# A change to a kernel

A Trainium2 kernel in raw Bass. Each change is traced through the code before it is run; then its result is given, and at the end why.

## The inputs

From the reference program:

~~~python
D_MODEL = 1024
BATCH = 1
SEQ = 512
DEPTH = 2
ATT_WIDTH = D_MODEL // 2
ATT_DIM = 64
ATT_HEADS = ATT_WIDTH // ATT_DIM
ATT_KV_HEADS = 2
KV_WIDTH = ATT_KV_HEADS * ATT_DIM
ROPE_DIM = ATT_DIM // 4
ROPE_THETA = 500000.0
CMP_BLOCK = 32
CMP_STRIDE = 16
SEL_BLOCK = 64
SEL_TOPK = 16
WINDOW = 512
Q_BLOCK = 128
FORCE_BONUS = 1.0e4
M_WIDTH = D_MODEL - ATT_WIDTH
M_HEADS = 4
M_DIM = M_WIDTH // M_HEADS
M_CHUNK = 64
M_CONV = 4
D_FF = ((8 * D_MODEL // 3 + 127) // 128) * 128
FFN_CONV = 3
RMS_EPS = 1e-6
IN_SIZES = (ATT_WIDTH, KV_WIDTH, KV_WIDTH, KV_WIDTH, KV_WIDTH, KV_WIDTH, KV_WIDTH,
            3 * ATT_HEADS, 2 * M_WIDTH, M_WIDTH, 2 * M_HEADS, M_WIDTH)
IN_COLS = sum(IN_SIZES)
kernel_name = 'hybrid_nsa_mlstm_convffn_adaln'
_drawn_inputs = setup_inputs
def setup_inputs(seed: int = 0) -> dict:
    key = jax.random.key(seed)
    ks = jax.random.split(key, 24)
    n = jax.random.normal
    L_ = DEPTH
    x = n(ks[0], (BATCH, SEQ, D_MODEL), jnp.float32)
    c = n(ks[1], (BATCH, D_MODEL), jnp.float32)
    offset = jax.random.randint(ks[2], (BATCH, 1), 0, 4096, dtype=jnp.int32)
    positions = offset + jnp.arange(SEQ, dtype=jnp.int32)[None, :]
    f_bias = jnp.linspace(3.0, 6.0, M_HEADS, dtype=jnp.float32)[None, :] + 0.1 * n(ks[3], (L_, M_HEADS))
    i_bias = 0.1 * n(ks[4], (L_, M_HEADS))
    return {
        'x': x,
        'c': c,
        'positions': positions,
        'norm1_g': 1.0 + 0.05 * n(ks[5], (L_, D_MODEL)),
        'norm2_g': 1.0 + 0.05 * n(ks[6], (L_, D_MODEL)),
        'ada_w': n(ks[7], (L_, D_MODEL, 6 * D_MODEL)) * (0.5 * D_MODEL ** -0.5),
        'ada_b': 0.02 * n(ks[8], (L_, 6 * D_MODEL)),
        'w_in': n(ks[9], (L_, D_MODEL, IN_COLS)) * D_MODEL ** -0.5,
        'cmp_pos': 0.1 * n(ks[10], (L_, 2, CMP_BLOCK, ATT_DIM)),
        'cmp_w1': n(ks[11], (L_, 2, CMP_BLOCK * ATT_DIM, ATT_DIM)) * (CMP_BLOCK * ATT_DIM) ** -0.5,
        'cmp_w2': n(ks[12], (L_, 2, ATT_DIM, ATT_DIM)) * ATT_DIM ** -0.5,
        'att_norm_g': 1.0 + 0.05 * n(ks[13], (L_, ATT_WIDTH)),
        'm_conv_w': n(ks[14], (L_, M_CONV, 2 * M_WIDTH)) * M_CONV ** -0.5,
        'm_conv_b': 0.02 * n(ks[15], (L_, 2 * M_WIDTH)),
        'm_gate_b': jnp.concatenate([i_bias, f_bias], axis=-1),
        'm_norm_g': 1.0 + 0.05 * n(ks[16], (L_, M_WIDTH)),
        'w_out': n(ks[17], (L_, D_MODEL, D_MODEL)) * D_MODEL ** -0.5,
        'ffn_up': n(ks[18], (L_, D_MODEL, 2 * D_FF)) * D_MODEL ** -0.5,
        'ffn_conv_w': n(ks[19], (L_, FFN_CONV, D_FF)) * FFN_CONV ** -0.5,
        'ffn_conv_b': 0.02 * n(ks[20], (L_, D_FF)),
        'ffn_down': n(ks[21], (L_, D_FF, D_MODEL)) * D_FF ** -0.5,
        'final_g': 1.0 + 0.05 * n(ks[22], (D_MODEL,)),
    }
def setup_inputs(seed=0):
    import zlib
    import numpy as np
    out = dict(_drawn_inputs(seed))
    spreads = {}
    factors = {'norm2_g': 2.8, 'att_norm_g': 3.295, 'm_conv_b': 8.0, 'm_norm_g': 3.756, 'ffn_conv_b': 8.0}
    for name, (base, spread) in spreads.items():
        noise = np.random.default_rng([zlib.crc32(name.encode()), seed]).standard_normal(out[name].shape)
        drawn = base * np.exp(spread * noise) if base else spread * noise
        out[name] = __import__('jax').numpy.asarray(drawn.astype(out[name].dtype))
    for name, factor in factors.items():
        out[name] = (out[name] * factor).astype(out[name].dtype)
    return out
~~~

## The kernel

This version passes the check below. Parts that the changes do not touch are left out, as marked.

~~~python
from contextlib import ExitStack
import numpy as np
import concourse.bass as bass
from concourse import mybir
dt = mybir.dt
F32, F32R, BF16 = dt.float32, dt.float32r, dt.bfloat16
ALU = mybir.AluOpType
ACT = mybir.ActivationFunctionType
AX = mybir.AxisListType
P = 128
D = 1024
T = 512
L = 2
KD = D // P
TT = T // P
F = 2816
KF = F // P
NH, DH, NG = 8, 64, 2
R = NH // NG
MH, MD = 4, 128
MC, FC = 4, 3
HALF = 8
CB, CS = 32, 16
# ... lines 24 to 33 left out
PARS = [("ada_b", 48), ("norm1_g", KD), ("norm2_g", KD), ("m_conv_w", 4 * KD), ("cmp_pos", CB),
        ("ffn_conv_b", KF), ("m_conv_b", KD), ("ffn_conv_w", 3 * KF), ("att_norm_g", KD // 2),
# ... lines 36 to 38 left out
U_QKV, U_MV, U_MO, U_MQK, U_OUT, U_UP, U_DOWN, UNITS = 0, 6, 8, 10, 14, 18, 40, 52
SLOT = 2048
RAW, HI = 3, 2
AUNITS = 24
ARING = 4
EARLY = 8
DOWN_K = [(0, 8), (8, 15), (15, 22)]
BODY = 6
LOOPED = KF // BODY * BODY
CREDIT = 2
PB = 5
NJ = 16
J_K, J_X = 8, 12
T_BANK = (4, 5, 7, 6)
# ... lines 53 to 58 stand in the diff
          att_norm_g, m_conv_w, m_conv_b, m_gate_b, m_norm_g, w_out, ffn_up, ffn_conv_w,
          ffn_conv_b, ffn_down, final_g, out):
    ctx = ExitStack()
    with ctx:
        cursor = [16512]
        def place(name, shape, dtype=F32, at=None):
            size = int(np.prod(shape[1:])) * (2 if dtype == BF16 else 4)
            if at is None:
                at = cursor[0]
                cursor[0] += (size + 31) // 32 * 32
            return nc.alloc_sbuf_tensor_at(name, shape, dtype, offset=at)
        xT = place("xT", [P, KD, T])
# ... lines 71 to 73 left out
        w_raw = place("w_raw", [P, RAW, SLOT])
        w_lo = place("w_lo", [P, RAW, SLOT], F32R, at=raw_at)
        w_hi = place("w_hi", [P, HI, SLOT], F32R)
# ... lines 77 to 79 left out
        asum = place("asum", [P, 2, T], at=hm_at)
# ... lines 81 to 85 left out
        ones = place("ones", [P, P])
        eps = place("eps", [P, 1])
        par_all = place("par_all", [P, 4, P])
        par = place("par", [P, NPAR])
        cact = place("cact", [P, KD])
# ... lines 91 to 95 left out
        gate_b = place("gate_b", [MH, L, 2])
        ada_at = cursor[0]
        a_raw = place("a_raw", [P, 2, SLOT])
        union = cursor[0]
        hid_hi = place("hid_hi", [P, KF, T], F32R)
        hid_lo = place("hid_lo", [P, KF, T], F32R)
# ... lines 102 to 105 left out
            def place(self, name, shape, dtype=F32):
                size = (int(np.prod(shape[1:])) * 4 + 31) // 32 * 32
                t = place(name, shape, dtype, at=self.at)
                self.at += size
                assert self.at <= self.stop, (name, self.at - self.stop)
                return t
        mix = Region(union, end)
        tok_at = mix.at
        tok = mix.place("tok", [P, NJ, TT, P])
        qk = place("qk", [P, NJ, T], F32R, at=tok_at)
        mw = place("mw", [P, 3, T], at=tok_at)
        mws = place("mws", [P, 2, W_ALL], at=tok_at + 3 * T * 4)
        v_sw = mix.place("v_sw", [P, TT, 2, NG, DH + 1])
        v_m = mix.place("v_m", [P, TT, MH, MD + 1])
        mixt_at = mix.at
        mixt = mix.place("mixt", [P, TT, D])
        a_mix = place("a_mix", [P, 2, SLOT], at=mixt_at)
        a_slot = [a_raw[:, 0, :], a_raw[:, 1, :], a_mix[:, 0, :], a_mix[:, 1, :]]
        mqk_at = mix.at
        mqk = mix.place("mqk", [P, 2 * MH, T])
        xab = place("xab", [P, 4, 2, CS // 2 * NCP], at=mqk_at)
        w1 = place("w1", [P, 2, CB // 2, DH], at=mqk_at + 8192)
        arow = mix.place("arow", [MH, T])
        late = mix.at
        pt = mix.place("pt", [P, 2, 2, T])
# ... lines 131 to 136 stand in the diff
        pos_i = place("pos_i", [P, TT], dt.int32, at=late + 4096)
        ang = place("ang", [P, TT, HALF], at=late + 4096 + 64)
        angn = place("angn", [P, TT, HALF], at=late + 4096 + 64 + 128)
        posf = place("posf", [P, TT], at=late + 4096 + 64 + 256)
        invf = place("invf", [P, HALF], at=late + 4096 + 64 + 288)
        over = place("over", [P, TT, HALF], at=late + 4096 + 64 + 320)
        att = Region(ada_at, union)
        ib, fb, fe, brow = (att.place(n, [MH, T]) for n in ("ib", "fb", "fe", "brow"))
# ... lines 145 to 162 left out
        ssq2 = att.place("ssq2", [P, TT, NH + MH])
        sqj = att.place("sqj", [P, MD])
        ffn = Region(ada_at, union)
        fy = ffn.place("fy", [P, 2, T])
        ft = ffn.place("ft", [P, 2, T])
        psum = ctx.enter_context(nc.psum_tensor("psum", [P, 8, T], F32))
        bank = [psum[:, i, :] for i in range(8)]
        def sem(name):
# ... lines 171 to 176 stand in the diff
        s_const, s_ang, s_sin = sem("s_const"), sem("s_ang"), sem("s_sin")
        s_prT, s_pall, s_cact, s_xT = sem("s_prT"), sem("s_pall"), sem("s_cact"), sem("s_xT")
        s_hi, s_lo, s_used = sem("s_hi"), sem("s_lo"), sem("s_used")
        s_aused, s_mod = sem("s_aused"), sem("s_mod")
        s_sqa, s_sql, s_ss, s_rt = sem("s_sqa"), sem("s_sql"), sem("s_ss"), sem("s_rt")
        s_hm, s_hhi, s_hlo = sem("s_hm"), sem("s_hhi"), sem("s_hlo")
        s_proj = sem("s_proj")
        s_qev, s_pev, s_mvev, s_moev = (sem(n) for n in ("s_qev", "s_pev", "s_mvev", "s_moev"))
        s_vone = sem("s_vone")
        s_cv1, s_cv2, s_cv3 = sem("s_cv1"), sem("s_cv2"), sem("s_cv3")
        s_rope = sem("s_rope")
        s_ift, s_ib, s_ln, s_rows, s_col, s_acol = (sem(n) for n in
                                                    ("s_ift", "s_ib", "s_ln", "s_rows", "s_col", "s_acol"))
        s_tp, s_thi, s_tev = sem("s_tp"), sem("s_thi"), sem("s_tev")
        s_hid, s_hids, s_cmp, s_cmpev = sem("s_hid"), sem("s_hids"), sem("s_cmp"), sem("s_cmpev")
        s_cS, s_csub, s_cexp, s_cT, s_cTev, s_cO, s_cev = (sem(n) for n in (
            "s_cS", "s_csub", "s_cexp", "s_cT", "s_cTev", "s_cO", "s_cev"))
        s_gat = sem("s_gat")
        s_S, s_nm, s_ST, s_exp, s_PV = (sem(n) for n in ("s_S", "s_nm", "s_ST", "s_exp", "s_PV"))
        s_nr, s_nrow = sem("s_nr"), sem("s_nrow")
        s_gated, s_comb, s_asq = sem("s_gated"), sem("s_comb"), sem("s_asq")
        s_mS, s_mW, s_mWS = sem("s_mS"), sem("s_mW"), sem("s_mWS")
        s_mO, s_mev = sem("s_mO"), sem("s_mev")
        s_rt2, s_rh, s_mixa, s_mixm = sem("s_rt2"), sem("s_rh"), sem("s_mixa"), sem("s_mixm")
        s_mT, s_mhi, s_mlo = sem("s_mT"), sem("s_mhi"), sem("s_mlo")
        s_xu = sem("s_xu")
        s_y1, s_y2, s_z, s_fv, s_fhi, s_flo = (sem(n) for n in (
            "s_y1", "s_y2", "s_z", "s_fv", "s_fhi", "s_flo"))
        s_fin, s_yT, s_yev = sem("s_fin"), sem("s_yT"), sem("s_yev")
# ... lines 206 to 214 left out
        def unit_used(eng, l, u):
            eng.wait_ge(s_used, l * UNITS + (u + 1 + CREDIT))
# ... lines 217 to 233 left out
        loads, where, tile_rows = [], {}, []
        for i, tile in enumerate(tiles):
            row = 0
            for name, src in tile:
                loads.append((i, row, src))
                where[name] = i * P + row
                row += src.shape[0]
            assert row <= P
            tile_rows.append(row)
        CROW, FROW = where["c"], where["final_g"]
        step_of = {name: n for name, n in PARS}
        step_of["ffn_conv_w"] = where["ffn_conv_w1"] - where["ffn_conv_w"]
        @block.sync
        def _(sp):
            for t in range(TT):
# ... lines 249 to 255 stand in the diff
            def slot(u, k, n):
                return w_raw[:, u % RAW, 0:k * n].rearrange("p (k n) -> p k n", k=k)
            def load_rows(l, u, w, col, n):
                half = (u % 2) * 4
                src = w.rearrange("l (k p) n -> l p k n", p=P)
                for i in range(2):
                    yield (slot(u, 4, n)[:, 2 * i:2 * i + 2, :],
                           src[l, :, half + 2 * i:half + 2 * i + 2, col:col + n])
            def load_cols(l, u, w, col, k0, k1):
                src = w.rearrange("l (k p) n -> l p k n", p=P)
# ... lines 266 to 277 stand in the diff
                elif u < 6:
                    half = (u % 2) * 4
                    src = w_in.rearrange("l (k p) n -> l p k n", p=P)
                    dst = slot(u, 4, 288)
                    load(l, u, [(dst[:, :, 0:280], src[l, :, half:half + 4, 1024:1304]),
                                (dst[:, :, 280:288], src[l, :, half:half + 4, C_IF:C_IF + 8])])
                elif u < U_MQK:
                    load(l, u, load_rows(l, u, w_in, C_MV if u < U_MO else C_MO, 512))
                else:
                    load(l, u, load_cols(l, u, w_in, C_MQK + (u - U_MQK) * 256, 0, KD))
            def load_up(l, u, j):
                src = ffn_up.rearrange("l (k p) n -> l p k n", p=P)
                dst = w_raw[:, u % RAW, :].rearrange("p (k n) -> p k n", k=KD)
# ... lines 291 to 308 stand in the diff
                for u in range(RAW, U_OUT):
                    load_w_in(l, u)
# ... lines 311 to 317 stand in the diff
                with sp.Fori(0, LOOPED // BODY) as i:
                    for s in range(BODY):
                        u = U_UP + s
                        sp.wait_ge(s_used, l * UNITS + i * BODY + (slot_need(u) + CREDIT))
                        src = ffn_up.rearrange("l (k p) n -> l p k n", p=P)
                        dst = w_raw[:, u % RAW, :].rearrange("p (k n) -> p k n", k=KD)
                        for side in range(2):
                            sp.dma_start(dst[:, :, side * P:(side + 1) * P],
                                         src[l, :, :, bass.ds(i * (BODY * P) + (s * P + side * F), P)])\
# ... lines 327 to 335 stand in the diff
                             otok[:, :, c8 * P:(c8 + 1) * P]).then_inc(s_out, 16)
            sp.wait_ge(s_out, 16 * KD)
        @block.gpsimd
        def _(pool):
            g = nc.gpsimd
            g.memset(ident[:], 0.0)
            g.memset(identb[:], 0.0)
            g.memset(tri[:], 0.0)
            g.memset(triT[:], 0.0)
            g.memset(ones[:], 1.0)
# ... lines 346 to 358 left out
            pool.drain().then_inc(s_flo, CREDIT)
            def low(l, u, i=0):
                pool.wait_ge(s_hi, l * UNITS + i * BODY + (u + 1))
                g.tensor_tensor(w_lo[:, u % RAW, :], w_raw[:, u % RAW, :],
                                w_hi[:, u % HI, :].bitcast(F32), ALU.subtract).then_inc(s_lo, 1)
            def low_part(l, u, n):
                pool.wait_ge(s_hi, l * UNITS + u + 1)
                g.tensor_tensor(w_lo[:, u % RAW, 0:n], w_raw[:, u % RAW, 0:n],
                                w_hi[:, u % HI, 0:n].bitcast(F32), ALU.subtract).then_inc(s_lo, 1)
            def square(first, norm, c8):
                pool.wait_ge(s_xu, first + c8 + 1)
                if c8 == 0:
                    pool.wait_ge(s_ss, norm)
                    g.tensor_tensor(hm[:, 2, :], xT[:, 0, :], xT[:, 0, :], ALU.mult)
                else:
                    g.tensor_tensor(rstd[:], xT[:, c8, :], xT[:, c8, :], ALU.mult)
# ... lines 375 to 382 left out
            with pool.Fori(0, L) as l:
                low(l, 0)
                pool.wait_ge(s_ss, 2 * l + 1)
# ... lines 386 to 418 left out
                def hidden_low(l, f, i, idx):
                    pool.wait_ge(s_fhi, l * KF + i * BODY + (f + 1))
# ... lines 421 to 423 left out
                with pool.Fori(0, LOOPED // BODY) as i:
# ... lines 425 to 427 left out
                for f in range(LOOPED, KF):
# ... lines 429 to 434 left out
                    hidden_low(l, f, 0, f)
                for q in range(4):
                    for d in range(3 * q + 2, min(3 * q + 5, UNITS - U_DOWN)):
                        k0, k1 = DOWN_K[d % 3]
                        low_part(l, U_DOWN + d, (k1 - k0) * 256)
                    for c8 in (2 * q, 2 * q + 1):
                        if c8 < KD - 2:
                            square(2 * KD + 2 * KD * l, 2 * l + 2, c8)
# ... lines 443 to 455 stand in the diff
                    s.activation(sin[:, :, i, :], ang[:], ACT.Sin)
                act.wait_ge(s_ang, 2)
                for i in range(2):
                    last = s.activation(cos[:, :, i, :], angn[:], ACT.Sin)
# ... lines 460 to 468 stand in the diff
            def high(l, u, i=0, n=SLOT):
                r = u % RAW
                before = u // RAW
                per = (UNITS + RAW - 1 - r) // RAW
                act.wait_ge(s_w[r], l * (32 * per) + i * (32 * BODY // RAW) + 32 * (before + 1))
                act.wait_ge(s_used, l * UNITS + i * BODY + (u - 1 + CREDIT))
                s.activation(w_hi[:, u % HI, 0:n], w_raw[:, r, 0:n], ACT.Copy).then_inc(s_hi, 1)
            def width(u):
# ... lines 477 to 479 left out
                    k0, k1 = DOWN_K[(u - U_DOWN) % 3]
                    return (k1 - k0) * 256
                return SLOT
            def norm_root(norm):
                act.wait_ge(s_ss, norm + 1)
                s.activation(rstd[:], bank[7], ACT.Sqrt, bias=eps[:, 0:1], scale=1.0 / D).then_inc(s_rt, 1)
            def norm_high(chunks, shift):
                for c8 in range(KD):
# ... lines 488 to 500 stand in the diff
                def conv_silu(c8):
                    act.wait_ge(s_cv2, l * 2 * MH + c8 + 1)
                    s.activation(mqk[:, c8, :], mqk[:, c8, :], ACT.Silu).then_inc(s_cv3, 1)
                def high_of(j, scale):
                    act.wait_ge(s_tp, l * NJ + (j - J_K + 4 if j >= J_K else j + 8) + 1)
                    b = T_BANK[(j - J_K + 4 if j >= J_K else j + 8) % 4]
                    s.activation(qk[:, j, :], bank[b], ACT.Copy, scale=scale).then_inc(s_thi, 1)
                for u in range(U_OUT):
# ... lines 509 to 513 left out
                    if u == U_MQK + 3:
                        act.wait_ge(s_col, l + 1)
                        cols = bank[6][:, 0:2 * TT * MH].rearrange("p (i t h) -> p i t h", i=2, t=TT)
                        s.activation(acol[:, 0], cols[:, 0], ACT.Copy)
                        s.activation(acol[:, 1], cols[:, 1], ACT.Exp, scale=-1.0).then_inc(s_acol, 1)
                    high(l, u + 2, n=width(u + 2))
                    if u == 1:
                        for t in range(TT):
                            projected(act, l, 0, t)
                            s.activation(tok[:, 0:NH, t, :].rearrange("p h (s d) -> p h s d", s=2),
                                         bank[t].rearrange("p (h s d) -> p h s d", h=NH, s=1)
                                         .broadcast_to([P, NH, 2, DH]), ACT.Copy).then_inc(s_qev, 1)
# ... lines 526 to 533 left out
                    if u == U_MQK:
                        act.wait_ge(s_hid, l + 1)
                        hid_ps = bank[4][0:DH, 0:4 * NCP].rearrange("p (i g n) -> p i g n", i=2, g=NG)
                        s.activation(hidk[:, :, 0:NC], hid_ps[:, 0, :, 0:NC], ACT.Silu)
                        for gr in range(NG):
                            last = s.activation(hidv[:, gr, :, 0:NC],
                                                hid_ps[:, 1, gr:gr + 1, 0:NC].broadcast_to([DH, 4, NC]), ACT.Silu)
                        last.then_inc(s_hids, 1)
                    if u == U_MQK + 1:
# ... lines 543 to 547 left out
                        s.activation(fe[:], fe[:], ACT.Ln, bias=ones[0:MH, 0:1]).then_inc(s_ln, 1)
# ... lines 549 to 553 left out
                def max_rows(g):
                    act.wait_ge(s_nr, l * 2 + g + 1)
                    s.activation(nrow[:, g, :], bank[6][0:8, :], ACT.Copy).then_inc(s_nrow, 1)
# ... lines 557 to 587 left out
                for c8 in range(KD):
                    act.wait_ge(s_mT, l * KD + c8 + 1)
                    s.activation(h_hi[:, c8, :], bank[c8 % 4], ACT.Copy,
# ... lines 591 to 593 left out
                last_squares(KD + 2 * KD * l, 2 * l + 1)
                norm_root(2 * l + 1)
                high(l, 19)
                norm_high(2 * KD * l + KD, 24)
                def hidden_step(l, f, i, idx):
                    unit_used(act, l, i * BODY + (U_UP + f))
                    a_ps = pair(f % 3)[0]
                    s.activation(fy[:, f % 2, :], a_ps, ACT.Identity,
                                 bias=par[:, bass.ds(idx + FB, 1)],
                                 scale=par[:, bass.ds(idx + FW + 2 * KF, 1)]).then_inc(s_y1, 1)
                    act.wait_ge(s_y2, l * KF + i * BODY + (f + 1))
                    s.activation(fy[:, f % 2, :], fy[:, f % 2, :], ACT.Silu).then_inc(s_z, 1)
                    act.wait_ge(s_fv, l * KF + i * BODY + (f + 1 + CREDIT))
                    s.activation(hid_hi[:, bass.ds(idx, 1), :], ft[:, f % 2:f % 2 + 1, :], ACT.Copy)\
                        .then_inc(s_fhi, 1)
                with act.Fori(0, LOOPED // BODY) as i:
                    for f in range(BODY):
                        high(l, U_UP + 2 + f, i)
                        hidden_step(l, f, i, i * BODY + f)
                for f in range(LOOPED, KF):
                    high(l, U_UP + 2 + f, n=width(U_UP + 2 + f))
# ... lines 615 to 621 stand in the diff
                s.activation(otok[:, :, c8 * P:(c8 + 1) * P],
                             bank[c8 % 4].rearrange("p (t n) -> p t n", t=TT), ACT.Copy).then_inc(s_yev, 1)
        @block.vector
        def _(dve):
            v = nc.vector
            PI = 3.1415925
            C1, C2 = 6.28125, 0.0019350051879882812
            C3 = float(2 * np.pi - C1 - C2)
# ... lines 630 to 636 stand in the diff
            v.tensor_tensor(ang[:], posf[:].unsqueeze(2).broadcast_to([P, TT, HALF]),
                            invf[:].unsqueeze(1).broadcast_to([P, TT, HALF]), ALU.mult)
            dve.drain()
            MAGIC = 12582912.0
            v.tensor_scalar(angn[:], ang[:], float(1 / (2 * np.pi)), MAGIC, ALU.mult, ALU.add)
            dve.drain()
            v.tensor_scalar(angn[:], angn[:], MAGIC, None, ALU.subtract)
            for step in (C1, C2, C3):
# ... lines 645 to 649 left out
            dve.drain().then_inc(s_ang, 1)
            v.tensor_scalar(over[:], angn[:], PI, -float(2 * np.pi), ALU.is_gt, ALU.mult)
            dve.drain()
            v.tensor_tensor(angn[:], angn[:], over[:], ALU.add)
            dve.drain()
            v.tensor_scalar(angn[:], angn[:], PI, -PI, ALU.min, ALU.max)
            dve.drain().then_inc(s_ang, 1)
            dve.wait_ge(s_prT, 1)
# ... lines 658 to 667 stand in the diff
                dve.drain()
                shift = (0, 24)[which]
                for c8 in range(KD + 1):
                    if c8 < KD:
                        if c8 >= 3:
                            dve.wait_ge(s_hlo, chunks + c8 - 2)
                        v.scalar_tensor_tensor(out=hm[:, c8 % 3, :], in0=xT[:, c8, :],
                                               scalar=am[:, which, c8:c8 + 1], in1=rstd[:],
                                               op0=ALU.mult, op1=ALU.mult).then_inc(s_hm, 1)
                    if c8 >= 1:
                        b = c8 - 1
                        dve.wait_ge(s_hhi, chunks + b + 1)
                        v.scalar_tensor_tensor(out=h_lo[:, b, :], in0=hm[:, b % 3, :],
# ... lines 681 to 702 stand in the diff
                        last = v.scalar_tensor_tensor(out=dst, in0=cols[:, kk, :], scalar=cact[:, k:k + 1], in1=dst,
                                                      op0=ALU.mult, op1=ALU.add)
                    if kk == KD // 2 - 1:
                        last.then_inc(s_aused, 1)
                    if k < KD - 1:
# ... lines 708 to 714 stand in the diff
                for name, n in PARS:
# ... lines 716 to 723 stand in the diff
                v.scalar_tensor_tensor(out=am[:, 0, :], in0=mod[:, 8:16], scalar=1.0, in1=par[:, N1:N1 + KD],
                                       op0=ALU.add, op1=ALU.mult)
                dve.drain().then_inc(s_mod, 1)
                norm(l, 2 * l, 2 * KD * l, 0)
                def doubled(j, t, src):
                    return v.tensor_copy(tok[:, j:j + NG, t, :].rearrange("p g (s d) -> p g s d", s=2),
                                         src.rearrange("p (g s d) -> p g s d", g=NG, s=1)
                                         .broadcast_to([P, NG, 2, DH]))
                for j in range(EARLY, 16):
                    ada(l, j)
                for i in range(TT, 3 * TT):
                    group, t = i // TT, i % TT
                    if i == 2 * TT:
                        for j in range(16, 20):
                            ada(l, j)
# ... lines 739 to 767 left out
                for j in range(20, AUNITS):
                    ada(l, j)
# ... lines 770 to 773 left out
                dve.wait_ge(s_ag, l * (AUNITS // 2) + AUNITS // 2)
# ... lines 775 to 790 left out
                for n in range(4):
                    dve.wait_ge(s_tp, l * NJ + n + 1)
                    for half in range(2):
                        p0, p1 = half * DH, (half + 1) * DH
                        src = bank[T_BANK[n]][p0:p1, :].rearrange("p (n c s) -> p n c s", s=2, c=CS // 2)
                        for ab in range(2):
                            col = CP + n // 2 * CS + ab * (CS // 2)
                            last = v.tensor_tensor(
                                xab[p0:p1, n, ab, :].rearrange("p (n c) -> p n c", c=CS // 2), src[:, :, :, half],
# ... lines 800 to 847 left out
                one = ones[0:MH, 0:1].broadcast_to([MH, T])
# ... lines 849 to 960 left out
                x_update(l, 16)
                norm(l, 2 * l + 1, 2 * KD * l + KD, 1)
                def hidden_step(l, f, i, idx):
                    a_ps, v_ps = pair(f % 3)
                    y = fy[:, f % 2, :]
                    dve.wait_ge(s_y1, l * KF + i * BODY + (f + 1))
                    v.scalar_tensor_tensor(out=y[:, 1:T], in0=a_ps[:, 0:T - 1],
                                           scalar=par[:, bass.ds(idx + FW + KF, 1)], in1=y[:, 1:T],
                                           op0=ALU.mult, op1=ALU.add)
                    dve.drain()
                    v.scalar_tensor_tensor(out=y[:, 2:T], in0=a_ps[:, 0:T - 2],
                                           scalar=par[:, bass.ds(idx + FW, 1)], in1=y[:, 2:T],
                                           op0=ALU.mult, op1=ALU.add).then_inc(s_y2, 1)
                    dve.wait_ge(s_z, l * KF + i * BODY + (f + 1))
                    dve.wait_ge(s_flo, l * KF + i * BODY + (f - 1 + CREDIT))
                    v.tensor_tensor(ft[:, f % 2, :], v_ps, y, ALU.mult).then_inc(s_fv, 1)
                with dve.Fori(0, LOOPED // BODY) as i:
                    for f in range(BODY):
# ... lines 979 to 985 stand in the diff
            for c8 in range(KD):
                if c8 >= 3:
                    dve.wait_ge(s_yT, c8 - 2)
                v.scalar_tensor_tensor(out=hm[:, c8 % 3, :], in0=xT[:, c8, :],
                                       scalar=par_all[:, FROW // P, FROW % P + c8:FROW % P + c8 + 1], in1=rstd[:],
                                       op0=ALU.mult, op1=ALU.mult).then_inc(s_fin, 1)
        @block.tensor
        def _(pe):
            m = nc.tensor.matmul
            pe.drain().then_inc(s_used, CREDIT)
            pe.wait_ge(s_const, 1)
            pe.wait_ge(s_par, 16 * len(loads))
            for i in range(4):
                n = tile_rows[i]
                last = nc.tensor.transpose(bank[7][:, i * P:i * P + n], prow[0:n, i, :], ident[0:n, 0:n])
            last.then_inc(s_prT, 1)
            pe.wait_ge(s_x, 16 * TT)
            for c8 in range(KD):
                if c8 >= 6:
                    pe.wait_ge(s_xu, c8 - 5)
                for t in range(TT):
# ... lines 1007 to 1016 stand in the diff
                pe.wait_ge(s_sqa, n + 1)
                m(bank[7], ones[:], hm[:, 2, :], start=True, stop=False)
                for i in range(2):
                    pe.wait_ge(s_sql, 2 * n + 1 + i)
                    last = m(bank[7], ones[:], hm[:, i, :], start=False, stop=(i == 1))
                last.then_inc(s_ss, 1)
            def three(ps, l_hi, l_lo, r_hi, r_lo, first, last):
                m(ps, l_hi, r_hi, start=first, stop=False)
# ... lines 1025 to 1038 left out
            def token_unit(l, u, n, between=None):
                group = u // 2
                pe.wait_ge(s_lo, l * UNITS + u + 1)
                for kk in range(4):
# ... lines 1043 to 1055 left out
                    if kk == 3:
                        last.then_inc(s_used, 1)
                    if between is not None:
                        between(kk)
            def column_unit(u, banks, nk, rhs, first, last, ready=None, between=None):
                for kk in range(nk):
                    if ready is not None:
                        ready(kk)
                    for e in range(2):
                        at = kk * 256 + e * P
                        hi, lo = rhs(kk)
                        ins = three(banks[e], w_hi[:, u % HI, at:at + P], w_lo[:, u % RAW, at:at + P], hi, lo,
                                    first and kk == 0, last and kk == nk - 1)
                    if kk == nk - 1:
                        ins.then_inc(s_used, 1)
                    if between is not None:
# ... lines 1072 to 1081 stand in the diff
                    def between(kk):
                        if (u, kk) in ada_at_step:
                            ada_sums(l, ada_at_step[u, kk])
                    return between
                for u in range(U_MV):
                    token_unit(l, u, 512 if u < 4 else 288, beside_ada(u))
                def transpose_chunk(n):
                    j = (J_X + n, J_K + n - 4, n - 8, n - 8)[n // 4]
# ... lines 1090 to 1216 left out
                for i in range(4):
                    u = U_MQK + i
                    pe.wait_ge(s_lo, l * UNITS + u + 1)
# ... lines 1220 to 1311 left out
                for q in range(4):
                    u = U_OUT + q
                    pe.wait_ge(s_lo, l * UNITS + u + 1)
                    if q == 3:
                        pe.wait_ge(s_xu, KD + 2 * KD * l + 2)
# ... lines 1317 to 1319 left out
                sum_squares(2 * l + 1)
                def up(l, f, i):
                    pe.wait_ge(s_lo, l * UNITS + i * BODY + (U_UP + f + 1))
                    pe.wait_ge(s_fv, l * KF + i * BODY + (f - 2 + CREDIT))
                    for kk in range(KD):
                        if f == 0:
                            pe.wait_ge(s_hlo, l * 2 * KD + KD + kk + 1)
                        for e in range(2):
                            at = kk * 256 + e * P
                            last = three(pair(f % 3)[e], w_hi[:, f % HI, at:at + P], w_lo[:, f % RAW, at:at + P],
                                         h_hi[:, kk, :], h_lo[:, kk, :], kk == 0, kk == KD - 1)
                    last.then_inc(s_used, 1)
                with pe.Fori(0, LOOPED // BODY) as i:
                    for f in range(BODY):
# ... lines 1334 to 1340 stand in the diff
                    if d % 3 == 0:
                        if q < 3:
                            pe.wait_ge(s_fv, l * KF + 20 + q + CREDIT)
                        else:
                            pe.wait_ge(s_xu, 2 * KD + 2 * KD * l + 2)
                    def made(kk):
                        pe.wait_ge(s_flo, l * KF + k0 + kk + 1 + CREDIT)
# ... lines 1348 to 1354 stand in the diff
                    pe.wait_ge(s_yev, c8 - 3)
                for t in range(TT):
                    last = nc.tensor.transpose(bank[c8 % 4][:, t * P:(t + 1) * P],
                                               hm[:, c8 % 3, t * P:(t + 1) * P], ident[:])
                last.then_inc(s_yT, 1)
NAMES = ["x", "c", "positions", "norm1_g", "norm2_g", "ada_w", "ada_b", "w_in", "cmp_pos", "cmp_w1", "cmp_w2",
         "att_norm_g", "m_conv_w", "m_conv_b", "m_gate_b", "m_norm_g", "w_out", "ffn_up", "ffn_conv_w",
         "ffn_conv_b", "ffn_down", "final_g"]
# ... lines 1363 to 1375 left out
~~~

## The check

Each version is built for the chip and then run in the instruction-level simulator with its race detector on. The run must end, and the outputs must be finite and agree with the reference within bounds. A version can fail by a data race, a semaphore race, a deadlock, NaN or inf, wrong values, a read of memory that it has not written, or a refusal by the build. The simulator fills memory that was never written with NaN and refuses most reads of bytes that still belong to an earlier tile.

## Change 1, to the kernel above

~~~diff
--- before.py
+++ after.py
@@ -53,6 +53,7 @@
 NW = NH * TT
 W_OFF = [0, 512, 896, 1152]
 W_ALL = 1280
+NEXT_AT = {18: 0, 20: 1, 21: 2, 22: 3, 23: 4, 25: 5, 27: 6, 29: 7}
 def slot_need(u):
     return u - 2 if u >= RAW else (0, -2, -1)[u]
 def build(nc, x, c, positions, norm1_g, norm2_g, ada_w, ada_b, w_in, cmp_pos, cmp_w1, cmp_w2,
@@ -131,6 +132,10 @@
         rt = place("rt", [P, 2, 14, 2 * TT, HALF], at=late)
         pT = place("pT", [P, TT, 2, P], at=late)
         gif = mix.place("gif", [P, TT, NGATE + 2 * MH])
+        asum0 = place("asum0", [P, 2, T], at=mixt_at - 8256)
+        a_mqk = place("a_mqk", [P, 2, SLOT], at=mqk_at)
+        a_tok = place("a_tok", [P, 2, SLOT], at=tok_at + 16384)
+        a_early = a_slot + [a[:, i, :] for a in (a_mqk, a_tok) for i in range(2)]
         xtok = place("xtok", [P, TT, D], at=tok_at)
         otok = place("otok", [P, TT, D], at=mixt_at)
         prow = place("prow", [P, 4, P], at=late)
@@ -171,6 +176,7 @@
             return ctx.enter_context(nc.semaphore(name))
         s_w = [sem(f"s_w{i}") for i in range(RAW)]
         s_a = [sem(f"s_a{i}") for i in range(ARING)]
+        s_e = [sem(f"s_e{i}") for i in range(EARLY)]
         s_asum, s_ag = sem("s_asum"), sem("s_ag")
         s_cw = sem("s_cw")
         s_x, s_par, s_pos, s_out = sem("s_x"), sem("s_par"), sem("s_pos"), sem("s_out")
@@ -249,7 +255,13 @@
                 sp.dma_start(xtok[:, t, :], x[0, t * P:(t + 1) * P, :]).then_inc(s_x, 16)
             sp.dma_start(gate_b[:], m_gate_b.rearrange("l (t h) -> h l t", t=2),
                          allow_slow_non_contiguous=True).then_inc(s_pos, 16)
+            sp.wait_ge(s_par, 16 * len(loads))
+            for i in range(EARLY):
+                sp.dma_start(a_early[i].rearrange("p (k n) -> p k n", k=KD // 2),
+                             ada_w.rearrange("l (k p) n -> l p k n", p=P)
+                             [0, :, i % 2 * 4:i % 2 * 4 + 4, i // 2 * T:(i // 2 + 1) * T]).then_inc(s_e[i], 16)
             def load(l, u, parts):
+                parts = list(parts)
                 sp.wait_ge(s_used, l * UNITS + slot_need(u) + CREDIT)
                 for dst, src in parts:
                     sp.dma_start(dst, src).then_inc(s_w[u % RAW], 16)
@@ -266,12 +278,17 @@
                 mid = (k1 - k0) // 2
                 for a, b in ((0, mid), (mid, k1 - k0)):
                     yield slot(u, k1 - k0, 256)[:, a:b, :], src[l, :, k0 + a:k0 + b, col:col + 256]
+            def ada_rows(l, j):
+                return ada_w.rearrange("l (k p) n -> l p k n", p=P)[
+                    l, :, j % 2 * 4:j % 2 * 4 + 4, j // 2 * T:(j // 2 + 1) * T]
             def load_ada(l, j):
-                sp.wait_ge(s_aused, l * AUNITS + max(j - ARING + 1, 0) + CREDIT)
-                sp.dma_start(a_slot[j % ARING].rearrange("p (k n) -> p k n", k=KD // 2),
-                             ada_w.rearrange("l (k p) n -> l p k n", p=P)
-                             [l, :, j % 2 * 4:j % 2 * 4 + 4, j // 2 * T:(j // 2 + 1) * T])\
+                sp.wait_ge(s_aused, l * AUNITS + max(j - ARING + 1, EARLY))
+                sp.dma_start(a_slot[j % ARING].rearrange("p (k n) -> p k n", k=KD // 2), ada_rows(l, j))\
                     .then_inc(s_a[j % ARING], 16)
+            def load_next(l, after, i):
+                sp.wait_ge(s_aused, l * AUNITS + (AUNITS + i))
+                sp.dma_start(a_slot[1].rearrange("p (k n) -> p k n", k=KD // 2), ada_rows(after, i))\
+                    .then_inc(s_e[i], 16)
             def load_w_in(l, u):
                 if u < 4:
                     load(l, u, load_rows(l, u, w_in, (u // 2) * 512, 512))
@@ -291,18 +308,11 @@
                 load(l, u, [(dst[:, :, 0:P], src[l, :, :, bass.ds(j * P, P)]),
                             (dst[:, :, P:2 * P], src[l, :, :, bass.ds(j * P + F, P)])])
             with sp.Fori(0, L) as l:
-                load_ada(l, 0)
-                load_ada(l, 1)
-                load_w_in(l, 0)
-                sp.wait_ge(s_used, l * UNITS + CREDIT)
-                for j in range(2, 6):
+                after = sp.snap(L - 1 - l)
+                for u in (1, 2, 0):
+                    load_w_in(l, u)
+                for j in range(EARLY, EARLY + 2):
                     load_ada(l, j)
-                load_w_in(l, 1)
-                load_ada(l, 6)
-                load_ada(l, 7)
-                load_w_in(l, 2)
-                load_ada(l, 8)
-                load_ada(l, 9)
                 for i in range(2):
                     sp.dma_start(w1[:, i, :, :], cmp_w1.rearrange("l i (c p) j -> l p i c j", p=P)[l, :, i])\
                         .then_inc(s_cw, 16)
@@ -311,7 +321,7 @@
                     for j in {3: range(10, 14), 4: range(14, 18), 5: (18, 19), 6: (20, 21), 8: (22, 23)}.get(u, ()):
                         load_ada(l, j)
                     if u == 11:
-                        sp.wait_ge(s_aused, l * AUNITS + AUNITS + CREDIT)
+                        sp.wait_ge(s_aused, l * AUNITS + AUNITS)
                         sp.dma_start(w2[:], cmp_w2.rearrange("l i j d -> l j i d")[l]).then_inc(s_cw, 16)
                 for u in range(U_OUT, U_UP):
                     load(l, u, load_cols(l, u, w_out, (u - U_OUT) * 256, 0, KD))
@@ -327,9 +337,13 @@
                                 .then_inc(s_w[u % RAW], 16)
                 for j in range(LOOPED, KF):
                     load_up(l, U_UP + j, j)
+                    if j in NEXT_AT:
+                        load_next(l, after, NEXT_AT[j])
                 for d in range(UNITS - U_DOWN):
                     u = U_DOWN + d
                     load(l, u, load_cols(l, u, ffn_down, (d // 3) * 256, *DOWN_K[d % 3]))
+                    if KF + d in NEXT_AT:
+                        load_next(l, after, NEXT_AT[KF + d])
             for c8 in range(KD):
                 sp.wait_ge(s_yev, c8 + 1)
                 sp.dma_start(out[0].rearrange("(t p) n -> p t n", p=P)[:, :, c8 * P:(c8 + 1) * P],
@@ -443,13 +457,10 @@
         @block.scalar
         def _(act):
             s = nc.scalar
+            act.dma_start(pos_i[:], positions[0].rearrange("(t p) -> p t", p=P),
+                          allow_slow_non_contiguous=True).then_inc(s_pos, 16)
             for i, row, src in sorted(loads, key=lambda x: -x[0]):
                 act.dma_start(prow[row:row + src.shape[0], i, :], src).then_inc(s_par, 16)
-            act.dma_start(pos_i[:], positions[0].rearrange("(t p) -> p t", p=P),
-                          allow_slow_non_contiguous=True).then_inc(s_pos, 16)
-            act.wait_ge(s_pall, 1)
-            s.activation(cact[:], par_all[:].rearrange("p a b -> p (a b)")[:, CROW:CROW + KD], ACT.Silu)\
-                .then_inc(s_cact, 1)
             def rope_tables():
                 act.wait_ge(s_ang, 1)
                 for i in range(2):
@@ -460,9 +471,11 @@
                 last.then_inc(s_sin, 1)
                 act.wait_ge(s_const, 1)
                 s.activation(identr[:], ident[0:8, :], ACT.Copy)
-            def last_squares(first, norm):
+            def last_squares(first, norm, late=None):
                 for i in range(2):
                     act.wait_ge(s_xu, first + KD - 1 + i)
+                    if late is not None and i == 0:
+                        act.wait_ge(s_ag, late)
                     if i == 0:
                         act.wait_ge(s_ss, norm)
                     s.activation(hm[:, i, :], xT[:, KD - 2 + i, :], ACT.Square).then_inc(s_sql, 1)
@@ -488,13 +501,19 @@
                     act.wait_ge(s_hm, chunks + c8 + 1)
                     s.activation(h_hi[:, c8, :], hm[:, c8 % 3, :], ACT.Identity,
                                  bias=mod[:, shift + c8:shift + c8 + 1]).then_inc(s_hhi, 1)
+            rope_tables()
+            act.wait_ge(s_pall, 1)
+            s.activation(cact[:], par_all[:].rearrange("p a b -> p (a b)")[:, CROW:CROW + KD], ACT.Silu)\
+                .then_inc(s_cact, 1)
+            for c8 in range(KD):
+                act.wait_ge(s_xT, c8 + 1)
+                s.activation(xT[:, c8, :], bank[c8 % 6], ACT.Copy).then_inc(s_xu, 1)
             last_squares(0, 0)
-            rope_tables()
             with act.Fori(0, L) as l:
+                norm_root(2 * l)
                 high(l, 0)
+                norm_high(2 * KD * l, 0)
                 high(l, 1)
-                norm_root(2 * l)
-                norm_high(2 * KD * l, 0)
                 def conv_first(c8):
                     s.activation(mqk[:, c8, :], bank[c8 % 4], ACT.Identity, bias=par[:, MB + c8:MB + c8 + 1],
                                  scale=par[:, MW + 3 * KD + c8:MW + 3 * KD + c8 + 1]).then_inc(s_cv1, 1)
@@ -615,7 +634,7 @@
                     hidden_step(l, f, 0, f)
                 for u in range(U_DOWN + 2, UNITS):
                     high(l, u, n=width(u))
-                last_squares(2 * KD + 2 * KD * l, 2 * l + 2)
+                last_squares(2 * KD + 2 * KD * l, 2 * l + 2, l * (AUNITS // 2) + (AUNITS + EARLY) // 2)
             norm_root(2 * L)
             for c8 in range(KD):
                 act.wait_ge(s_yT, c8 + 1)
@@ -630,7 +649,6 @@
             inv = (np.float32(500000.0) ** (-np.arange(0, 2 * HALF, 2, dtype=np.float32) / np.float32(2 * HALF)))
             for i in range(HALF):
                 v.memset(invf[:, i:i + 1], float(inv[i]))
-            dve.drain().then_inc(s_aused, CREDIT)
             dve.wait_ge(s_pos, 32)
             v.tensor_copy(posf[:], pos_i[:])
             dve.drain().then_inc(s_fv, CREDIT)
@@ -658,10 +676,6 @@
             for i in range(4):
                 last = v.tensor_copy(par_all[:, i, 0:tile_rows[i]], bank[7][:, i * P:i * P + tile_rows[i]])
             last.then_inc(s_pall, 1)
-            for c8 in range(KD):
-                dve.wait_ge(s_xT, c8 + 1)
-                v.tensor_copy(xT[:, c8, :], bank[c8 % 6]).then_inc(s_xu, 1)
-            dve.drain()
             def norm(l, n, chunks, which):
                 dve.wait_ge(s_rt, n + 1)
                 v.reciprocal(rstd[:], rstd[:])
@@ -681,22 +695,21 @@
                                                scalar=mod[:, shift + b:shift + b + 1],
                                                in1=h_hi[:, b, :].bitcast(F32),
                                                op0=ALU.add, op1=ALU.subtract).then_inc(s_hlo, 1)
-            def x_update(l, gate):
+            def x_update(l, gate, ada=None):
                 for q in range(4):
+                    for i in (4, 5) if q == 0 else (5 + q,) if q < 3 else ():
+                        if ada is not None:
+                            ada(l, AUNITS + i)
                     unit_used(dve, l, U_OUT + q if gate == 16 else U_DOWN + 3 * q + 2)
                     for e in range(2):
                         c8 = 2 * q + e
                         ps = (pair((q + 2) % 3) if gate == 16 else pair((q + 1) % 3))[e]
                         v.scalar_tensor_tensor(out=xT[:, c8, :], in0=ps, scalar=mod[:, gate + c8:gate + c8 + 1],
                                                in1=xT[:, c8, :], op0=ALU.mult, op1=ALU.add).then_inc(s_xu, 1)
-            def ada(l, j):
-                g, cols = j // 2, a_slot[j % ARING].rearrange("p (k n) -> p k n", k=KD // 2)
-                if j % 2 == 0:
-                    dve.drain()
-                    dve.wait_ge(*((s_ag, l * (AUNITS // 2) + g - 1) if g >= 2 else (s_ss, 2 * l + 1)))
-                dve.wait_ge(s_a[j % ARING], l * (16 * AUNITS // ARING) + 16 * (j // ARING + 1))
+            def multiply(j, src, sums):
+                cols, dst = src.rearrange("p (k n) -> p k n", k=KD // 2), sums[:, j // 2 % 2, :]
                 for kk in range(KD // 2):
-                    k, dst = j % 2 * (KD // 2) + kk, asum[:, g % 2, :]
+                    k = j % 2 * (KD // 2) + kk
                     if k == 0:
                         last = v.tensor_scalar(dst, cols[:, kk, :], cact[:, k:k + 1], None, ALU.mult)
                     else:
@@ -708,7 +721,22 @@
                         dve.drain()
                     else:
                         dve.drain().then_inc(s_asum, 1)
+            def ada(l, j):
+                if j % 2 == 0:
+                    dve.drain()
+                    dve.wait_ge(s_ag, l * (AUNITS // 2) + j // 2 - 1)
+                if j < AUNITS:
+                    dve.wait_ge(s_a[j % ARING], l * (16 * (AUNITS - EARLY) // ARING) + 16 * ((j - EARLY) // ARING + 1))
+                    multiply(j, a_slot[j % ARING], asum)
+                else:
+                    dve.wait_ge(s_e[j - AUNITS], 16 * l + 32)
+                    multiply(j, a_slot[1], asum)
             dve.wait_ge(s_cact, 1)
+            for j in range(EARLY):
+                if j % 2 == 0 and j >= 4:
+                    dve.wait_ge(s_ag, j // 2 - 1)
+                dve.wait_ge(s_e[j], 16)
+                multiply(j, a_early[j], asum0)
             with dve.Fori(0, L) as l:
                 flat = par_all[:].rearrange("p a b -> p (a b)")
                 at = 0
@@ -716,8 +744,6 @@
                     v.tensor_copy(par[:, at:at + n], flat[:, bass.ds(l * step_of[name] + where[name], n)])
                     at += n
                 dve.drain()
-                for j in range(EARLY):
-                    ada(l, j)
                 dve.wait_ge(s_ag, l * (AUNITS // 2) + EARLY // 2)
                 v.tensor_tensor(mod[:, 0:16], bank[6][:, 0:16], par[:, AB:AB + 16], ALU.add)
                 dve.drain()
@@ -979,7 +1005,8 @@
                         hidden_step(l, f, i, i * BODY + f)
                 for f in range(LOOPED, KF):
                     hidden_step(l, f, 0, f)
-                x_update(l, 40)
+                    ada(l, AUNITS + f - LOOPED)
+                x_update(l, 40, ada)
             dve.wait_ge(s_rt, 2 * L + 1)
             v.reciprocal(rstd[:], rstd[:])
             dve.drain()
@@ -1007,10 +1034,11 @@
                     last = nc.tensor.transpose(bank[c8 % 6][:, t * P:(t + 1) * P],
                                                xtok[:, t, c8 * P:(c8 + 1) * P], ident[:])
                 last.then_inc(s_xT, 1)
-            def ada_sums(l, g):
+            def ada_sums(l, g, src=asum):
                 pe.wait_ge(s_asum, l * (AUNITS // 2) + g + 1)
                 for i in range(4):
-                    last = m(bank[6][:, 4 * g + i:4 * g + i + 1], asum[:, g % 2, i * P:(i + 1) * P], ones[:, 0:1],
+                    at = 4 * (g % (AUNITS // 2)) + i
+                    last = m(bank[6][:, at:at + 1], src[:, g % 2, i * P:(i + 1) * P], ones[:, 0:1],
                              start=True, stop=True)
                 last.then_inc(s_ag, 1)
             def sum_squares(n):
@@ -1072,10 +1100,10 @@
                         between(kk)
             def h_of(k):
                 return h_hi[:, k, :], h_lo[:, k, :]
+            sum_squares(0)
+            for g in range(EARLY // 2):
+                ada_sums(0, g, asum0)
             with pe.Fori(0, L) as l:
-                sum_squares(2 * l)
-                for g in range(EARLY // 2):
-                    ada_sums(l, g)
                 ada_at_step = {(1, 3): 4, (2, 1): 5, (2, 3): 6, (3, 1): 7, (5, 1): 8, (5, 3): 9, (7, 1): 10,
                                (7, 3): 11}
                 def beside_ada(u):
@@ -1334,7 +1362,11 @@
                         up(l, f, i)
                 for f in range(LOOPED, KF):
                     up(l, f, 0)
+                    if f == LOOPED + 2:
+                        ada_sums(l, AUNITS // 2)
                 for d in range(UNITS - U_DOWN):
+                    if d in (1, 5, 8):
+                        ada_sums(l, AUNITS // 2 + {1: 1, 5: 2, 8: 3}[d])
                     u, q = U_DOWN + d, d // 3
                     k0, k1 = DOWN_K[d % 3]
                     pe.wait_ge(s_lo, l * UNITS + u + 1)
@@ -1348,7 +1380,7 @@
                     column_unit(u, pair((q + 1) % 3), k1 - k0,
                                 lambda kk: (hid_hi[:, k0 + kk, :], hid_lo[:, k0 + kk, :]),
                                 d % 3 == 0, d % 3 == 2, made if q == 0 else None)
-            sum_squares(2 * L)
+                sum_squares(2 * l + 2)
             for c8 in range(KD):
                 pe.wait_ge(s_fin, c8 + 1)
                 if c8 >= 4:
~~~

### Trace

1. Hunks in order.
- `NEXT_AT` is a schedule.
- `asum0`, `a_mqk`, `a_tok`, `a_early` are new SBUF aliases, and `s_e[8]` is new.
- SP preloads eight ada units, `load_ada` loses CREDIT, and `load_next` uses `a_slot[1]`. `after` is snapped, units load in order 1, 2, 0, and the `w2` wait changes.
- ACT moves the `pos_i` DMA, the rope tables, `cact` and the xT copies. `last_squares` gains an `s_ag` wait, and `norm_root` comes first.
- DVE loses the credit and the xT copies. `multiply` and `ada` are split, the early loop precedes the Fori, and ada runs inside the FFN.
- PE's `ada_sums` gets a source and a modulo (bank 6). `sum_squares` moves.

2. Do the new aliases stay in bounds? `a_mqk` is 2*2048*4 = 16384 bytes, and `mqk` is 8*512*4 = 16384. `xtok` takes the first 16384 bytes of `tok` (32768), and `a_tok` takes the second half. `v_m` is 4*4*129*4 = 8256, so `asum0` (4096) begins exactly at `v_m`. `prow` and the rope scratch start at `late`, past `arow`. No early buffer overlaps another.

3. Who overwrites the early buffers in layer 0? `w1` lies in `a_mqk`. Its DMA follows `load_ada(l, 8)`, which waits for `s_aused` >= max(5, 8) = 8, so all eight early units are consumed. `tok` and `v_m` values written from projections follow PE units, and PE runs its four early `ada_sums` before any unit.

4. `v_m` also has a ones column (`s_vone`), and seven of those columns fall inside `asum0`. `hid_hi` covers `v_m` in each FFN, so the ones must be rewritten every layer. The pool code after `pool.wait_ge(s_ss, 2 * l + 1)` is left out. If the memset stands directly there, `s_ss` = 1 does not imply that the early sums finished, because PE increments it before `ada_sums(0, g, asum0)`. `low(l, 0)` needs `s_hi` = 1, which waits for unit 0's DMA but not for `s_aused`. This stays open: the memset's place and its waits are not printed.

5. Semaphore counts. `s_aused` gets 8 early, then 16 + 8 = 24 per layer. `load_next(0, after, 0)` waits for 24 = 8+16, i=7 waits for 31, and layer 1 with i=0 waits for 48. In layer 1, `load_ada` 8 waits for 32 = 8+24. Unit 12 waits for 24l+9, so unit 8 has left its slot. The `w2` wait, 24l+24, means all current-layer units are consumed. Every CREDIT removed from the `s_aused` waits has its increment removed too.

6. `s_asum` and `s_ag` get 4 early, then 12 per layer. Group 12 waits for `s_asum` 12l+13, which is 12l+4+8+1. `ada(l, 24)` waits for `s_ag` 12l+11, so group 10, the last user of half 0, is done. `ada(l, 30)` waits for 12l+14, covering group 13. The early loop at j=4 waits for 1 and at j=6 for 2. Loop top waits for 12l+4: in layer 1 that is 16 = 4+12.

7. `s_a`: each slot gets 4 loads a layer, 64, equal to 16*16//4. For j=8 the wait is 64l+16, for j=23 it is 64l+64. `s_e[i]` reaches 16, 32, 48, and the waits are 16, then 16l+32. One DMA is in flight per semaphore.

8. Does the one-slot chain deadlock?
- SP: up 18, next0; up 20, next1 (needs unit 24 consumed, after hidden_step 18); up 21, next2 (after step 19); d0, next3 (after step 20); d1, next4 (after step 21, whose weights were loaded at j=21).
- PE waits for group 12 after up 20, needing units 24 and 25. Both are available without up 21.
- Group 13, before d1, needs unit 27, from next3, issued after d0's load. That load needs only up 19 used.
- At d3, SP needs d0 used and unit 28 consumed, and that waits for group 12. Unit 29 then arrives, and PE reaches d5 needing group 14 (28, 29).
- At d5, SP needs d2 used and unit 29 consumed. Unit 30 runs after x_update q=0.
- At d7, SP needs d4 used and unit 30 consumed. Unit 31 runs after q=1 (d5 used), before PE's wait ahead of d8.
- Pool's squares 0 and 1 stand before low d5. They need q=0, which needs unit 29, loaded at d3. No cycle.

9. FFN memory. `fy` and `ft` take 8192 bytes from `ada_at`, and `a_raw[:, 1]` starts right after. The att tensors there are dead once up 16 is used, through `s_lo` and `s_fv`. `asum` aliases hm 0 and 1. DVE finished norm 2l+1, having waited for every `s_hhi`, and pool's square writes only hm 2. ACT's later write to hm 0 waits for `s_ag` 12l+16, exactly the last group: closed by `act.wait_ge(s_ag, late)`.

10. Bank 6. Next-layer sums write columns 0..15 after `mod[:, 16:48]` was taken upstream. The `first_mm` flag clears bits and leaves data, as the Trainium skill's PSUM page states, so earlier columns survive. DVE reads them at loop top after `s_ag`, and PE's next bank-6 write needs a later DVE `s_asum`. The definition of `pair` is not printed, but `T_BANK` and the bank 6 and 7 uses fit banks 0..5 for it.

11. Moved xT copies. ACT increments `s_xu` after each and PE's reuse waits for `c8 - 5`. ACT waits for `s_pall` first, so bank 7's par copies precede `sum_squares(0)`. DVE reads xT only after `s_rt`. Rope needs `s_ang`, produced before DVE waits for `s_prT`, and `pos_i` is issued without a wait. No startup cycle.

12. Weight order 1, 2, 0 has needs 52l-2, 52l-1 and 52l plus CREDIT, increasing. The last covers the removed explicit wait before `w1`. ACT's `norm_root`, `high(0)`, `norm_high` sequence needs only `s_ss`, the unit 0 load and mod from `s_ag`. `after` is 1 then 0, in range. The second reload is harmless and its sums are waited for.

13. Weighing: counts, ring reuse and the interleaving all close. The riskiest new access is `asum0` over `v_m`. Its PE readers precede every PE-driven `v_m` write, but the ones-column memset is unseen. A data race there is the main alternative. The printed lines point to a pass.

Verdict before the run: it passes the check (chance of passing: 66 in 100).

### Result

The version passed the check.

## Why change 1 passed

A near version failed with a data race:

~~~text
RaceCondition: Single-core race (core 0)
WRITE(asum_57) without proper synchronization with prior op READ(hm_56) which is DVE instruction #84, but this WRITE is only synchronized with DVE instructions through #83.
[cut]
~~~

From that version to this one:

~~~diff
--- before.py
+++ after.py
@@ -54,5 +54,5 @@
 W_OFF = [0, 512, 896, 1152]
 W_ALL = 1280
-NEXT_AT = {1: 4, 3: 5, 5: 6, 7: 7}
+NEXT_AT = {18: 0, 20: 1, 21: 2, 22: 3, 23: 4, 25: 5, 27: 6, 29: 7}
 def slot_need(u):
     return u - 2 if u >= RAW else (0, -2, -1)[u]
@@ -262,4 +262,5 @@
                              [0, :, i % 2 * 4:i % 2 * 4 + 4, i // 2 * T:(i // 2 + 1) * T]).then_inc(s_e[i], 16)
             def load(l, u, parts):
+                parts = list(parts)
                 sp.wait_ge(s_used, l * UNITS + slot_need(u) + CREDIT)
                 for dst, src in parts:
@@ -285,7 +286,7 @@
                 sp.dma_start(a_slot[j % ARING].rearrange("p (k n) -> p k n", k=KD // 2), ada_rows(l, j))\
                     .then_inc(s_a[j % ARING], 16)
-            def load_next(l, i):
+            def load_next(l, after, i):
                 sp.wait_ge(s_aused, l * AUNITS + (AUNITS + i))
-                sp.dma_start(a_slot[1].rearrange("p (k n) -> p k n", k=KD // 2), ada_rows(L - 1 - l, i))\
+                sp.dma_start(a_slot[1].rearrange("p (k n) -> p k n", k=KD // 2), ada_rows(after, i))\
                     .then_inc(s_e[i], 16)
             def load_w_in(l, u):
@@ -308,4 +309,5 @@
                             (dst[:, :, P:2 * P], src[l, :, :, bass.ds(j * P + F, P)])])
             with sp.Fori(0, L) as l:
+                after = sp.snap(L - 1 - l)
                 for u in (1, 2, 0):
                     load_w_in(l, u)
@@ -336,10 +338,11 @@
                 for j in range(LOOPED, KF):
                     load_up(l, U_UP + j, j)
-                    load_next(l, j - LOOPED)
+                    if j in NEXT_AT:
+                        load_next(l, after, NEXT_AT[j])
                 for d in range(UNITS - U_DOWN):
                     u = U_DOWN + d
-                    if d in NEXT_AT:
-                        load_next(l, NEXT_AT[d])
                     load(l, u, load_cols(l, u, ffn_down, (d // 3) * 256, *DOWN_K[d % 3]))
+                    if KF + d in NEXT_AT:
+                        load_next(l, after, NEXT_AT[KF + d])
             for c8 in range(KD):
                 sp.wait_ge(s_yev, c8 + 1)
@@ -721,4 +724,5 @@
             def ada(l, j):
                 if j % 2 == 0:
+                    dve.drain()
                     dve.wait_ge(s_ag, l * (AUNITS // 2) + j // 2 - 1)
                 if j < AUNITS:
~~~

The place that could most easily break is the first `ada(l, j)` after `norm`, on one engine. `asum` stands at `hm_at`, so its halves lie over `hm` 0 and 1. `norm` ends with `scalar_tensor_tensor` reads of `hm[:, b % 3, :]`: b = 6 reads chunk 0 and b = 7 reads chunk 1. Then `ada(l, 8)` writes `asum` half 0. Its waits on `s_ag` and `s_a` prove that PE and a DMA finished, not that DVE's own last reads did.

`dve.drain()` at the top of even `ada` units orders them. The kernel before the change had the same drain in `ada`.

The near version lacked it, and its message matches: WRITE(asum) against READ(hm) of DVE #84, synchronised only through #83. The site is likely `ada(l, 8)`; the message does not name it. In the FFN, drains in `hidden_step` stand between `norm` and `ada(l, 24)`.

The deciding rule comes from the message: program order on DVE does not order a write behind an earlier read. The Trainium skill's VectorE page measures same-engine read-after-write as unsafe. It also says the next op does not start until the pipe empties unless it is not held, and does not measure this write-after-read. Harm on a chip is not run.

The trace in hindsight. The forecast was right, but the trace never examined `ada(l, 8)` straight after `norm` or named `dve.drain()` in `ada`. Its step 9 came nearest, resting on "having waited for every `s_hhi`", which says nothing of DVE's own last reads. What carried the forecast was steps 5 to 8, whose counts recompute.

False: step 9, "pool's square writes only hm 2". For `c8` above 0 the printed line writes `rstd[:]`. Slightly off: step 4, "`hid_hi` covers `v_m`". `hid_hi` ends 45056 bytes past `union` and `v_m` ends at 45184, so the last 128 bytes, with the last ones column, lie under `hid_lo`; the need to rewrite the ones stands.

Step 4's open doubt about the ones column rested on left-out lines; the pass shows no race there in the simulator. Step 9's "att tensors there are dead" and step 10's `pair` banks also rested on left-out lines. The `s_used` wait printed before the first `load_next` shows up 15 used, not up 16.

To carry over. When a change moves or rewrites a helper whose output aliases a buffer that the same engine has just read, find the drain or same-engine wait between the last read and the first aliased write; waits on other engines' semaphores that do not prove that last read finished do not supply it.
